# A change to a kernel

A Trainium2 kernel in Tile for eight cores. Each change is traced through the code before it is run; then its result is given, and at the end why.

## The inputs

From the reference program:

~~~python
D_MODEL = 1024
BATCH = 1
SEQ = 1024
DEPTH = 1
GRID_W = 64
CTX_LEN = 256
N_MOD = 6
EPS = 1e-6
NEG_INF = -1e30
HEAD_DIM = 64
NA_WIDTH = D_MODEL // 2
NA_HEADS = NA_WIDTH // HEAD_DIM
LRU_WIDTH = D_MODEL // 4
LRU_HEADS = 4
LRU_BLOCK = LRU_WIDTH // LRU_HEADS
SC_WIDTH = D_MODEL - NA_WIDTH - LRU_WIDTH
COL_Q = 0
COL_K = COL_Q + NA_WIDTH
COL_V = COL_K + NA_WIDTH
COL_RX = COL_V + NA_WIDTH
COL_RG = COL_RX + LRU_WIDTH
COL_SB = COL_RG + LRU_WIDTH
COL_SC = COL_SB + SC_WIDTH
COL_SX = COL_SC + SC_WIDTH
IN_WIDTH = COL_SX + SC_WIDTH
LRU_CONV = 4
LRU_CONV_LEFT = 2
RG_C = 8.0
SC_CONV = 3
SC_CONV_LEFT = 1
WIN_R = 8
WIN_C = 16
Q_COLS = 16
K_COLS = 32
N_EXPERTS = 16
N_GROUPS = 4
E_PER_GROUP = N_EXPERTS // N_GROUPS
TOP_K = 2
D_EXPERT = 512
kernel_name = 'hybrid_na_rglru_shortconv_moe_dit'
~~~

The reference program's inputs, by name, type and shape, before any split over the cores:

~~~text
x: bfloat16 [1, 1024, 1024]
c: bfloat16 [1, 1024]
ctx: bfloat16 [1, 256, 1024]
c_ctx: bfloat16 [1024]
w_ada: bfloat16 [1, 1024, 6144]
b_ada: bfloat16 [1, 6144]
norm_mix_g: bfloat16 [1, 1024]
w_in: bfloat16 [1, 1024, 2816]
lru_conv_w: bfloat16 [1, 4, 256]
lru_conv_b: bfloat16 [1, 256]
rg_w: bfloat16 [1, 2, 2, 4, 64, 64]
rg_b: bfloat16 [1, 2, 2, 256]
rg_lam: bfloat16 [1, 2, 256]
na_rpb: bfloat16 [1, 8, 15, 31]
sc_conv_w: bfloat16 [1, 3, 256]
sc_conv_b: bfloat16 [1, 256]
mix_out_g: bfloat16 [1, 1024]
w_out: bfloat16 [1, 1024, 1024]
norm_ffn_g: bfloat16 [1, 1024]
w_router: bfloat16 [1024, 16]
b_router: bfloat16 [16]
w_gate: bfloat16 [1, 16, 1024, 512]
w_up: bfloat16 [1, 16, 1024, 512]
w_down: bfloat16 [1, 16, 512, 1024]
final_g: bfloat16 [1024]
~~~

## The kernel

This version passes the check below. Parts that the changes do not touch are left out, as marked.

~~~python
import numpy as np
import ml_dtypes
import concourse.bass as bass
from concourse import mybir
from concourse.libnrt import PhysicalAddress, get_dma_mask_from_physical, logical_to_physical_core_id
A = mybir.AluOpType
F = mybir.ActivationFunctionType
X = mybir.AxisListType.X
bf = mybir.dt.bfloat16
f32 = mybir.dt.float32
f32r = mybir.dt.float32r
ALL = ("core_a", "core_b", "hbm")
G8 = [list(range(8))]
CAP = 40
ROUNDS = ((40, 16), (56, 40), (96, 40))
NEG = -1e30
NARM = 512
DBG = False
def input_shard_spec():
    return {
        "x": (None, ALL, None),
        "ctx": (None, ALL, None),
# ... lines 23 to 39 left out
COLCLS = [0, 1, 1, 2]
def _consts():
# ... lines 42 to 48 left out
    iota = np.tile(np.arange(1, CAP + 1), (128, 1))
# ... lines 50 to 60 left out
    for rh in range(2):
        for cb in (0, 1, 3):
            m = np.full((8, 16, 12, 32), NEG)
            for r_ in range(8):
                row = rh * 8 + 7 - r_
                r0 = min(max(row - 4, 0), 8)
                for c_ in range(16):
                    col = cb * 16 + 15 - c_
                    c0 = min(max(col - 8, 0), 48)
                    for j in range(12):
                        kr = rh * 4 + j
                        if r0 <= kr < r0 + 8:
                            lo = c0 - KC0[cb]
                            m[r_, c_, j, lo : lo + 16] = 0
            masks[:, rh * 3 + COLCLS[cb], :] = m.reshape(128, 384)
    return pack, b16(sel), b16(masks)
def kernel(tc, ins, outs):
    nc = tc.nc
    V, S, P, T, Y = nc.vector, nc.scalar, nc.gpsimd, nc.tensor, nc.sync
# ... lines 80 to 84 left out
    def dbg(name, ap, shape, dt):
        if DBG:
            d = nc.dram_tensor(name, list(shape), dt)
            Y.dma_start(out=d[:], in_=ap)
    with tc.sbuf_pool(name="per", bufs=1) as per, tc.psum_pool(name="ps", bufs=2) as ps:
        def mm():
            return ps.tile([128, 512], f32, tag="mm", name="mm")
        def big():
            return ps.tile([128, 1024], f32, tag="s", name="s")
        def tt():
            return ps.tile([128, 1024], bf, tag="t", name="t")
        def tf():
            return ps.tile([128, 512], f32, tag="t", name="tf")
        x_sb = per.tile([128, 1024], bf, name="x_sb")
        idt = per.tile([128, 128], bf, name="idt")
        pack = per.tile([128, pack_np.shape[1] - 128], bf, name="pack")
        wo = per.tile([128, 8, 1024], bf, name="wo")
        wg = per.tile([128, 2, 8, 512], bf, name="wg")
        wu0 = per.tile([128, 8, 512], bf, name="wu0")
        g2b = per.tile([128, 1024], f32, name="g2b")
        af = per.tile([128, 8], f32, name="af")
        sf = per.tile([128, 8], f32, name="sf")
        g5b = per.tile([128, 1024], bf, name="g5b")
        vT = per.tile([128, 64], f32, name="vT")
        vT2 = per.tile([128, 16], f32, name="vT2")
        mhalf = per.tile([128, 1], f32, name="mhalf")
        wrA = per.tile([128, 8, 16], f32, name="wrA")
        cb16 = per.tile([128, 16], f32, name="cb16")
        yr = per.tile([128, 8, 128], f32, name="yr")
# ... lines 114 to 119 left out
        identf = per.tile([128, 128], f32, name="identf")
        with tc.sbuf_pool(name="ea", bufs=1) as ea:
            with tc.sbuf_pool(name="e0", bufs=1) as e0:
                ctx_sb = e0.tile([32, 1024], bf, name="ctx_sb")
                vr = e0.tile([64, 128], bf, name="vr")
                vr2 = e0.tile([16, 128], bf, name="vr2")
                wi_raw = e0.tile([128, 2816], bf, name="wi_raw")
                wa = e0.tile([128, 2048], bf, name="wa")
                wa2 = e0.tile([128, 4096], bf, name="wa2")
                sel = ea.tile([128, 64], bf, name="sel")
                V.memset(vr[:], 0.0)
                rs = ea.tile([128, 2], f32, name="rs")
                V.memset(rs[:], 0.0)
                vrb = ea.tile([16, 128], bf, name="vrb")
                V.memset(vr2[:], 0.0)
                rb = ea.tile([1, 832], bf, name="rb")
# ... lines 136 to 153 left out
                rb_d = nc.dram_tensor("rb_d", [832], bf)
                Y.dma_start(out=rb_d[:].unsqueeze(0), in_=rb[:])
                tb = ea.tile([128, 6, 384], bf, name="tb")
# ... lines 157 to 161 left out
                rgw = ea.tile([128, 2, 2, 32], bf, name="rgw")
# ... lines 163 to 165 left out
                ms = ea.tile([128, 2], f32, name="ms")
                junk = e0.tile([128, 1024], bf, name="junk")
# ... lines 168 to 179 left out
                for h in range(2):
                    xs_ = e0.tile([128, 4, 160], bf, name=f"xs{h}")
# ... lines 182 to 184 left out
                    xT.append(ea.tile([128, 8, 640], bf, name=f"xr{h}"))
                def xk(k):
                    return xT[k // 4][:, :, (k % 4) * 160 : (k % 4) * 160 + 160]
                pv = tt()
                T.transpose(pv[:, 0:64], vr[:], ident[0:64, 0:64])
                V.tensor_copy(vT[:], pv[:, 0:64])
                th = ea.tile([128, 2], f32, name="th")
                condf = ea.tile([128, 2], f32, name="condf")
                cond = ea.tile([128, 2, 2], bf, name="cond")
# ... lines 194 to 201 left out
                msend = ea.tile([128, 32], f32, name="msend")
# ... lines 203 to 206 left out
                v2 = ea.tile([128, 16], f32, name="v2")
                V.tensor_copy(v2[:], pv[:, 0:16])
                V.tensor_copy(vT2[:], pv[:, 16:32])
                hb = ea.tile([64, 2], f32, name="hb")
                V.tensor_scalar(out=hb[:], in0=v2[0:64, 5:7], scalar1=0.5, scalar2=None, op0=A.mult)
                sp = ea.tile([64, 4], f32, name="sp")
# ... lines 213 to 218 left out
                sp4 = ea.tile([64, 1], f32, name="sp4")
                V.tensor_scalar(out=sp4[:], in0=sp[:, 3:4], scalar1=-4.0, scalar2=None, op0=A.mult)
                ws = e0.tile([128, 8, 384], bf, name="ws")
# ... lines 222 to 229 left out
                wr = e0.tile([128, 8, 384], bf, name="wr")
                mr = ea.tile([128, 8, 32], f32, name="mr")
                rsg = ea.tile([128, 8, 2], f32, name="rsg")
                with tc.collective(replica_groups=G8, shared_outs=[xT[0][:], xT[1][:], wr[:], mr[:], rsg[:]], sems=5) as cc:
                    AG = "R p f -> S p R f"
# ... lines 235 to 238 left out
                    i4 = cc.remote_dma_broadcast_einops(xT[1][:], xs[1][:].rearrange("p k t -> p (k t)"), remote_sem=cc.sems[4], repeat=AG)
                    cc.wait_inc(cc.sems[0], i0, acquire=[xT[0][:]])
                    cc.wait_inc(cc.sems[1], i1, acquire=[rsg[:]])
                    cc.wait_inc(cc.sems[2], i2, acquire=[mr[:]])
                    cc.wait_inc(cc.sems[3], i3, acquire=[wr[:]])
                    cc.wait_inc(cc.sems[4], i4, acquire=[xT[1][:]])
                rsr = ea.tile([128, 8, 160], f32, name="rsr")
                prs = [tf(), tf()]
# ... lines 247 to 251 left out
                m48 = ea.tile([128, 2, 48], f32, name="m48")
                mred = ea.tile([128, 32], f32, name="mred")
# ... lines 254 to 260 left out
                am = ea.tile([128, 2, 8], f32, name="am")
                shb = ea.tile([128, 2, 8, 2], bf, name="shb")
                V.scalar_tensor_tensor(out=am[:], in0=m48[:, :, 8:16], scalar=1.0, in1=vT[:, 56:64].unsqueeze(1).to_broadcast([128, 2, 8]), op0=A.add, op1=A.mult)
                V.tensor_copy(shb[:, :, :, 0], m48[:, :, 0:8])
                V.tensor_tensor(out=shb[:, :, :, 1], in0=m48[:, :, 0:8], in1=shb[:, :, :, 0], op=A.subtract)
                def gate(ap):
                    V.tensor_scalar(out=ap, in0=am[0 : ap.shape[0], 0, 0:1], scalar1=0.0, scalar2=None, op0=A.mult)
                mk = ea.tile([128, 6, 384], bf, name="mk")
# ... lines 269 to 285 left out
                wl = ea.tile([128, 2, 8, 384], bf, name="wl")
                wc = ea.tile([128, 2, 8, 256], bf, name="wc")
# ... lines 288 to 296 left out
            with tc.sbuf_pool(name="e1", bufs=1, reuse_waits="tile") as e1, tc.sbuf_pool(name="wk", bufs=2, reuse_waits="tile") as wk:
                Qhh = e1.tile([128, 8, 128], bf, name="Qhh")
                Qlo = e1.tile([128, 8, 128], bf, name="Qlo")
                Kst = e1.tile([128, 1280], bf, name="Kst")
                KW = e1.tile([128, 4, 16, 32], bf, name="KW")
                VW = e1.tile([64, 4, 16, 32], f32, name="VW")
                VTc = e1.tile([64, 256], f32, name="VTc")
                ones = e1.tile([128, 128], bf, name="ones")
                VO = e1.tile([128, 18, 128], f32, name="VO")
                P.memset(ones[:], 1.0)
                P.memset(VO[:, :, 64:128], 1.0)
                RXs = e1.tile([128, 1027], bf, name="RXs")
                RXc = e1.tile([128, 259], bf, name="RXc")
                gel = e1.tile([32, 1024], f32, name="gel")
                sb_ = e1.tile([32, 1024], f32, name="sb_")
                CX = e1.tile([32, 1026], f32, name="CX")
                ysend = e1.tile([128, 1024], f32, name="ysend")
                for t_, a, b in ((RXs, 0, 2), (RXs, 1026, 1027), (RXc, 0, 2), (RXc, 258, 259), (CX, 0, 1), (CX, 1025, 1026)):
                    P.memset(t_[:, a:b], 0.0)
                def proj(out, w, c0, c1, rhs):
                    for z in range(2):
                        for k in range(8):
                            T.matmul(out, lhsT=w[:, z, k, c0:c1], rhs=rhs(k), start=z == 0 and k == 0, stop=z == 1 and k == 7)
                def split(dst, src, bias):
                    S.activation(dst[64:128], src, F.Identity, bias=bias)
                    V.scalar_tensor_tensor(out=dst[0:64], in0=src, scalar=bias, in1=dst[64:128], op0=A.add, op1=A.subtract)
                def ksplit(t0, n, ut, bias):
                    S.activation(Kst[0:64, t0 : t0 + n], ut[0:64, 0:n], F.Identity, bias=bias)
                    V.scalar_tensor_tensor(out=Kst[64:128, t0 : t0 + n], in0=ut[0:64, 0:n], scalar=bias, in1=Kst[0:64, t0 : t0 + n], op0=A.add, op1=A.subtract)
                rsc = rsr[:, :, 128:160]
                def lat_mm(i, h):
                    pu = mm()
                    proj(pu[:], wl, i * 128, i * 128 + 128, lambda k: xk(k)[:, h * 4 : h * 4 + 4, 0:128])
                    return pu
                def lat(i, pus=None):
                    for h in range(2):
                        t0 = h * 512
                        pu = pus[h] if pus else lat_mm(i, h)
                        ut = wk.tile([128, 512], f32, name="ut")
# ... lines 336 to 375 left out
                msend2 = ea.tile([128, 32], f32, name="msend2")
                V.tensor_reduce(out=msend2[:], in_=pm[:, 0:64].rearrange("p (m a) -> p m a", a=2), axis=X, op=A.add)
                mr2 = ea.tile([128, 8, 32], f32, name="mr2")
                with tc.collective(replica_groups=G8, shared_outs=[mr2[:]], sems=1) as cc:
                    (recv,) = cc.sems
                    inc = cc.remote_dma_broadcast_einops(mr2[:], msend2[:], remote_sem=recv, repeat="R p f -> S p R f")
                    cc.wait_inc(recv, inc, acquire=[mr2[:]])
                bu = ea.tile([128, 5], f32, name="bu")
                bu2 = ea.tile([128, 5], f32, name="bu2")
# ... lines 385 to 390 left out
                ut = wk.tile([128, 512], f32, name="ut")
                V.tensor_tensor(out=ut[64:128, 0:256].rearrange("p (r t) -> p r t", t=32), in0=pu[64:128, 0:256].rearrange("p (r t) -> p r t", t=32), in1=rsc[64:128], op=A.mult)
                split(RXc[:, 2:258], ut[64:128, 0:256], bu[64:128, 4:5])
                diag = e1.tile([128, 4, 128], bf, name="diag")
                for k in range(4):
                    P.tensor_scalar(out=diag[:, k, :], in0=addi, scalar1=v2[:, k : k + 1], scalar2=None, op0=A.mult)
                rx = e1.tile([128, 1280], bf, name="rx")
# ... lines 398 to 403 left out
                bb = e1.tile([64, 1280], f32, name="bb")
                ti = e1.tile([64, 1280], f32, name="ti")
                tr = e1.tile([64, 1280], f32, name="tr")
                sq = e1.tile([64, 1280], f32, name="sq")
# ... lines 408 to 433 left out
                ut = wk.tile([128, 512], f32, name="ut")
# ... lines 435 to 450 left out
                def scores(i):
# ... lines 452 to 459 left out
                    nm = wk.tile([128, 1], f32, name="nm")
                    V.tensor_reduce(out=nm[:], in_=s[:, 256:896], axis=X, op=A.max, negate=True)
                    dg = wk.tile([128, 128], bf, name="dg")
                    V.tensor_scalar(out=dg[:], in0=ident, scalar1=nm[:], scalar2=None, op0=A.mult)
                    return dg
                def attend(i, dg, yp):
# ... lines 466 to 475 left out
                    pT = wk.tile([128, 640], f32, name="pT")
# ... lines 477 to 481 left out
                for i in range(8):
                    if i % 4 == 0:
                        yp = mm()
                    if i < 7:
                        dgs.append(scores(i + 1))
                    attend(i, dgs[i], yp)
                    rh, cb = i // 4, i % 4
                    y_ = yp[:, cb * 128 : cb * 128 + 128]
                    rc = wk.tile([64, 128], f32, name="rc")
                    V.reciprocal(rc[:], y_[64:128, :])
                    V.tensor_tensor(
                        out=ysend[0:64, rh * 512 : rh * 512 + 512].rearrange("p (r b c) -> p b r c", r=8, b=4)[:, cb],
                        in0=y_[0:64, ::-1].rearrange("p (r c) -> p r c", c=16),
                        in1=rc[:, ::-1].rearrange("p (r c) -> p r c", c=16),
# ... lines 496 to 499 left out
                hr = bb[0:32, 0:1024]
                S.copy(hr, hh[32:64, 256:1280][:, ::-1])
                P.tensor_tensor(out=hr, in0=hr, in1=hh[0:32, 256:1280], op=A.add)
                V.tensor_tensor(out=ysend[64:96, :], in0=hr, in1=gel[:], op=A.mult)
                sc = e1.tile([32, 1024], f32, name="sc")
                V.tensor_scalar(out=sc[:], in0=CX[:, 0:1024], scalar1=v2[0:32, 8:9], scalar2=v2[0:32, 11:12], op0=A.mult, op1=A.add)
                for k in (1, 2):
                    V.scalar_tensor_tensor(out=sc[:], in0=CX[:, k : k + 1024], scalar=v2[0:32, 8 + k : 9 + k], in1=sc[:], op0=A.mult, op1=A.add)
                V.tensor_tensor(out=ysend[96:128, :], in0=sc[:], in1=sb_[:], op=A.mult)
                dbg("d_ysend", ysend[:], [128, 1024], f32)
                with tc.collective(replica_groups=G8, shared_outs=[yr[:]], sems=1) as cc:
                    (recv,) = cc.sems
                    inc = cc.remote_dma_broadcast_einops(yr[:], ysend[:], remote_sem=recv, rearrange="R p (S f) -> S p R f")
                    cc.wait_inc(recv, inc, acquire=[yr[:]])
                mred2 = ea.tile([128, 32], f32, name="mred2")
                V.tensor_reduce(out=mred2[:], in_=mr2[:].rearrange("p r c -> p c r"), axis=X, op=A.add)
                V.tensor_tensor(out=m48[:, 0, 16:48], in0=mred2[:], in1=vT[:, 24:56], op=A.add)
                m48b = ea.tile([128, 8], bf, name="m48b")
                V.tensor_copy(m48b[:], m48[:, 0, 40:48])
                V.tensor_copy(sf[:], m48[:, 0, 24:32])
                for ci, dst in enumerate((g2b, g5b)):
                    pr = big()
                    for k in range(8):
                        if ci == 0:
                            T.matmul(pr[:, k * 128 : k * 128 + 128], lhsT=m48[:, 0, 16 + k : 17 + k].to_broadcast([128, 128]), rhs=identf[:], start=True, stop=True)
                        else:
                            T.matmul(pr[:, k * 128 : k * 128 + 128], lhsT=m48b[:, k : k + 1].to_broadcast([128, 128]), rhs=ident, start=True, stop=True)
                    for h in range(2):
                        S.copy(dst[:, h * 512 : h * 512 + 512], pr[:, h * 512 : h * 512 + 512])
            V.tensor_copy(wo[:, 0, 0:1], bu[:, 0:1])
            V.tensor_copy(wu0[:, 0, 0:1], bu[:, 0:1])
            for j in range(2):
                V.tensor_copy(wg[:, j, 0, 0:1], bu[:, 0:1])
            for (a, n, lo) in ((0, 64, 0), (64, 32, 512), (96, 32, 768)):
                Y.dma_start(out=wo[a : a + n], in_=ins["w_out"][0, lo : lo + 8 * n].rearrange("(r p) d -> p r d", p=n))
            for j in range(2):
                Y.dma_start(out=wg[:, j], in_=ins["w_gate"][0, j].rearrange("(k p) n -> p k n", p=128))
                if j == 0:
                    Y.dma_start(out=wu0[:], in_=ins["w_up"][0, 0].rearrange("(k p) n -> p k n", p=128))
            wrb = ea.tile([128, 8, 16], bf, name="wrb")
            wrf = ea.tile([128, 8, 16], f32, name="wrf")
            Y.dma_start(out=wrb[:], in_=ins["w_router"][:].rearrange("(k p) e -> p k e", p=128))
            P.tensor_copy(wrf[:], wrb[:])
            V.scalar_tensor_tensor(out=af[:], in0=m48[:, 0, 32:40], scalar=1.0, in1=vT2[:, 0:8], op0=A.add, op1=A.mult)
            P.tensor_tensor(out=wrA[:], in0=wrf[:], in1=af[:].unsqueeze(2).to_broadcast([128, 8, 16]), op=A.mult)
            brt = ea.tile([1, 16], bf, name="brt")
            Y.dma_start(out=brt[:], in_=ins["b_router"][:].unsqueeze(0))
            pcr = mm()
            for k in range(8):
                T.matmul(pcr[0:1, 0:16], lhsT=m48[:, 0, 24 + k : 25 + k], rhs=wrf[:, k, :], start=k == 0, stop=k == 7)
            crow = ea.tile([1, 16], f32, name="crow")
            V.tensor_tensor(out=crow[:], in0=pcr[0:1, 0:16], in1=brt[:], op=A.add)
            onesf = ea.tile([1, 128], f32, name="onesf")
            V.memset(onesf[:], 1.0)
            pcr2 = mm()
            T.matmul(pcr2[:, 0:16], lhsT=onesf[:], rhs=crow[:], start=True, stop=True)
            V.tensor_copy(cb16[:], pcr2[:, 0:16])
        with tc.sbuf_pool(name="la", bufs=1, reuse_waits="tile") as la, tc.sbuf_pool(name="lw", bufs=2, reuse_waits="tile") as lw:
            wd = la.tile([128, 8, 1024], bf, name="wd")
            wu1 = la.tile([128, 8, 512], bf, name="wu1")
            fgb = la.tile([128, 1024], bf, name="fgb")
            for ap in (wu1[:, 0, 0:1], wd[:, 0, 0:1], wd[:, 4, 0:1], fgb[:, 0:1]):
                V.tensor_scalar(out=ap, in0=yr[:, 0, 0:1], scalar1=0.0, scalar2=None, op0=A.mult)
            Y.dma_start(out=wu1[:], in_=ins["w_up"][0, 1].rearrange("(k p) n -> p k n", p=128))
            for j in range(2):
                Y.dma_start(out=wd[:, 4 * j : 4 * j + 4], in_=ins["w_down"][0, j].rearrange("(k p) n -> p k n", p=128))
            Y.dma_start(out=fgb[:], in_=ins["final_g"][:].partition_broadcast(128))
            y2 = la.tile([128, 8, 128], f32r, name="y2")
            grpf = la.tile([128, 128], f32r, name="grpf")
            P.tensor_copy(grpf[:], grp)
            S.activation(y2[:, 0:4], yr[:, 0:4], F.Square)
            V.tensor_tensor(out=y2[:, 4:8], in0=yr[:, 4:8], in1=yr[:, 4:8], op=A.mult)
            pg = mm()
            for r in range(8):
                T.matmul(pg[:, 0:128], lhsT=grpf[:], rhs=y2[:, r, :], start=r == 0, stop=r == 7)
            rg = la.tile([128, 128], f32, name="rg")
            V.tensor_scalar(out=rg[:], in0=pg[:, 0:128], scalar1=1e-6, scalar2=None, op0=A.add)
            S.activation(rg[:], rg[:], F.Sqrt)
            warm = la.tile([128, 1], f32, name="warm")
            S.activation(warm[:], rg[:, 0:1], F.Exp, scale=0.0)
            V.reciprocal(rg[:], rg[:])
            yh = la.tile([128, 2, 8, 128], bf, name="yh")
            yf = la.tile([128, 8, 128], f32, name="yf")
            for r in range(8):
                V.scalar_tensor_tensor(out=yf[:, r, :], in0=yr[:, r, :], scalar=vT2[:, 8 + r : 9 + r], in1=rg[:], op0=A.mult, op1=A.mult)
                S.copy(yh[:, 0, r, :], yf[:, r, :])
                V.tensor_tensor(out=yh[:, 1, r, :], in0=yf[:, r, :], in1=yh[:, 0, r, :], op=A.subtract)
            x1 = la.tile([128, 1024], f32, name="x1")
            st = la.tile([128, 12], f32, name="st")
            jk = la.tile([128, 1024], bf, name="jk")
            x1T = la.tile([128, 1024], f32, name="x1T")
            pieces = ((0, 512), (512, 256), (768, 256))
            for i, (o, w_) in enumerate(pieces):
                o_ = slice(o, o + w_)
                po = mm()
                for r in range(8):
                    for z in range(2):
                        T.matmul(po[:, 0:w_], lhsT=yh[:, z, r, :], rhs=wo[:, r, o_], start=z == 0 and r == 0, stop=z == 1 and r == 7)
                V.tensor_tensor(out=x1[:, o_], in0=po[:, 0:w_], in1=g2b[:, o_], op=A.mult)
                V.tensor_tensor(out=x1[:, o_], in0=x1[:, o_], in1=x_sb[:, o_], op=A.add)
                S.activation(jk[:, o_], x1[:, o_], F.Square, accum_out=st[:, 8 + i : 9 + i])
                px = tf()
                for k in range(w_ // 128):
                    T.transpose(px[:, k * 128 : k * 128 + 128], x1[:, o + k * 128 : o + k * 128 + 128], identf[:])
                (V.tensor_copy if i == 2 else S.copy)(x1T[:, o_], px[:, 0:w_])
            dbg("d_x1", x1[:], [128, 1024], f32)
            V.tensor_reduce(out=st[:, 0:1], in_=st[:, 8:11], axis=X, op=A.add)
            V.tensor_scalar(out=st[:, 1:2], in0=st[:, 0:1], scalar1=1 / 1024, scalar2=1e-6, op0=A.mult, op1=A.add)
            P.tensor_tensor(out=st[:, 1:2], in0=st[:, 1:2], in1=mhalf[:], op=A.pow)
            pl = big()
            for k in range(8):
                T.matmul(pl[:, 0:16], lhsT=x1T[:, k * 128 : k * 128 + 128], rhs=wrA[:, k, :], start=k == 0, stop=k == 7)
            lg = la.tile([128, 4, 4], f32, name="lg")
            lgv = lg[:].rearrange("p a b -> p (a b)")
            V.scalar_tensor_tensor(out=lgv, in0=pl[:, 0:16], scalar=st[:, 1:2], in1=cb16[:], op0=A.mult, op1=A.add)
            h2 = la.tile([128, 1024], bf, name="h2")
            P.tensor_scalar(out=h2[:], in0=x1[:], scalar1=st[:, 1:2], scalar2=None, op0=A.mult)
            dbg("d_lg", lgv, [128, 16], f32)
            V.tensor_reduce(out=st[:, 2:3], in_=lgv, axis=X, op=A.max, negate=True)
            ex = la.tile([128, 4, 4], f32, name="ex")
            S.activation(ex[:].rearrange("p a b -> p (a b)"), lgv, F.Exp, bias=st[:, 2:3])
            m1 = la.tile([128, 4], f32, name="m1")
            m2 = la.tile([128, 4], f32, name="m2")
            e2 = la.tile([128, 4, 4], f32, name="e2")
            es = la.tile([128, 4, 4], f32, name="es")
            gs = la.tile([128, 4], f32, name="gs")
            sl = la.tile([128, 4, 4], f32, name="sl")
            wt = la.tile([128, 4, 4], f32, name="wt")
            V.tensor_reduce(out=m1[:], in_=lg[:], axis=X, op=A.max)
            V.tensor_tensor(out=e2[:], in0=lg[:], in1=m1[:].unsqueeze(2).to_broadcast([128, 4, 4]), op=A.is_equal)
            V.scalar_tensor_tensor(out=e2[:], in0=e2[:], scalar=NEG, in1=lg[:], op0=A.mult, op1=A.add)
            V.tensor_reduce(out=m2[:], in_=e2[:], axis=X, op=A.max)
            V.tensor_tensor(out=sl[:], in0=lg[:], in1=m2[:].unsqueeze(2).to_broadcast([128, 4, 4]), op=A.is_ge)
            V.tensor_tensor(out=es[:], in0=ex[:], in1=sl[:], op=A.mult)
            V.tensor_reduce(out=gs[:], in_=es[:], axis=X, op=A.add)
            V.tensor_reduce(out=st[:, 3:4], in_=gs[:], axis=X, op=A.max)
            V.tensor_scalar(out=gs[:], in0=gs[:], scalar1=st[:, 3:4], scalar2=None, op0=A.is_ge)
            slb = la.tile([128, 16], bf, name="slb")
            slb3 = slb[:].rearrange("p (a b) -> p a b", a=4)
            V.tensor_tensor(out=slb3, in0=sl[:], in1=gs[:].unsqueeze(2).to_broadcast([128, 4, 4]), op=A.mult)
            pp_ = mm()
            T.matmul(pp_[:, 0:16], lhsT=upper, rhs=slb[:], start=True, stop=True)
            p1 = la.tile([128, 16], bf, name="p1")
            V.scalar_tensor_tensor(out=p1[:], in0=pp_[:, 0:16], scalar=1.0, in1=slb[:], op0=A.add, op1=A.mult)
            def dispatch(pb, n):
                D = []
                for h in range(2):
                    D_ = la.tile([128, 8, n], bf, name=f"D{h}")
                    V.tensor_tensor(
                        out=D_[:],
                        in0=iota[:, 0:n].unsqueeze(1).to_broadcast([128, 8, n]),
                        in1=pb[:, h * 8 : h * 8 + 8].unsqueeze(2).to_broadcast([128, 8, n]),
                        op=A.is_equal,
                    )
                    D.append(D_)
                return D
# ... lines 656 to 659 left out
            onesb = la.tile([128, 128], bf, name="onesb")
# ... lines 661 to 663 left out
            cm = la.tile([128, 1], f32, name="cm")
            V.tensor_reduce(out=cm[:], in_=pcn[:, 0:16], axis=X, op=A.max)
            cmr = la.tile([128, 8], f32, name="cmr")
            cmi = la.tile([128, 1], mybir.dt.int32, name="cmi")
            def moe_send(base, n, with_counts):
                if base:
                    pb1 = la.tile([128, 16], bf, name="pb1")
                    V.tensor_scalar(out=pb1[:], in0=p1[:], scalar1=-float(base), scalar2=None, op0=A.add)
                    D = dispatch(pb1, n)
                else:
                    D = D_first
                xg = []
                for hf in range(2):
                    xd = la.tile([128, 8, 4, 2 * n], bf, name=f"xd{hf}")
                    for d4 in range(4):
                        dt_ = hf * 4 + d4
                        pd = (mm(), big())
                        for h in range(2):
                            T.matmul(pd[h][:, 0 : 8 * n], lhsT=h2[:, dt_ * 128 : dt_ * 128 + 128], rhs=D[h][:], start=True, stop=True)
                        for h in range(2):
                            src = pd[h][:, 0 : 8 * n].rearrange("p (s f) -> p s f", s=4)
                            dst = xd[:, h * 4 : h * 4 + 4, d4, :]
                            if h == 0:
                                V.tensor_scalar(out=dst, in0=src, scalar1=af[:, dt_ : dt_ + 1], scalar2=sf[:, dt_ : dt_ + 1], op0=A.mult, op1=A.add)
                            else:
                                S.activation(dst, src, F.Identity, bias=sf[:, dt_ : dt_ + 1], scale=af[:, dt_ : dt_ + 1])
                    xg_ = la.tile([128, 8, 8 * n], bf, name=f"xg{hf}")
                    outs_ = [xg_[:]] + ([cmr[:]] if with_counts and hf == 0 else [])
                    with tc.collective(replica_groups=G8, shared_outs=outs_, sems=len(outs_)) as cc:
                        inc = cc.remote_dma_broadcast_einops(xg_[:], xd[:].rearrange("p s d f -> p s (d f)"), remote_sem=cc.sems[0], rearrange="R p S f -> S p R f")
                        if len(outs_) > 1:
                            inc2 = cc.remote_dma_broadcast_einops(cmr[:].unsqueeze(2), cm[:], remote_sem=cc.sems[1], repeat="R p f -> S p R f")
                        cc.wait_inc(cc.sems[0], inc, acquire=[xg_[:]])
                        if len(outs_) > 1:
                            cc.wait_inc(cc.sems[1], inc2, acquire=[cmr[:]])
                    xg.append(xg_)
                return xg, D
            def moe_weights(n, D, wt_, x=""):
                tiles = [(o, min(16, n - o)) for o in range(0, n, 16)]
                nt = len(tiles)
                Wt = la.tile([128, 2 * nt, 128], bf, name=f"Wt{x}")
                for j in range(2):
                    pw = tt()
                    Dw = la.tile([128, 8 * n], bf, name=f"Dw{j}")
                    for (o, z) in tiles:
                        for h in range(2):
                            P.tensor_tensor(
# ... lines 711 to 714 left out
                            )
                    for t, (o, z) in enumerate(tiles):
                        T.transpose(pw[0 : 8 * z, t * 128 : t * 128 + 128], Dw[:, 8 * o : 8 * o + 8 * z], ident)
                        V.tensor_copy(Wt[0 : 8 * z, j * nt + t, :], pw[0 : 8 * z, t * 128 : t * 128 + 128])
                return Wt, tiles
            def moe_expert(j, n, xg, tiles, x=""):
                nt = len(tiles)
                hid = la.tile([128, 4, 8 * n], bf, name=f"hid{j}")
                for m in range(4):
                    pgu = big()
                    for w_, o in ((wg[:, j], 0), ((wu0, wu1)[j], 512)):
                        for k in range(8):
                            d0 = (k % 4) * 2 * n + j * n
                            T.matmul(pgu[:, o : o + 8 * n], lhsT=w_[:, k, m * 128 : m * 128 + 128], rhs=xg[k // 4][:, :, d0 : d0 + n], start=k == 0, stop=k == 7)
                    sg = lw.tile([128, 8 * n], bf, name="sg")
                    S.activation(sg[:], pgu[:, 0 : 8 * n], F.Silu)
                    for (o, z) in tiles:
                        V.tensor_tensor(
                            out=hid[:, m, 8 * o : 8 * o + 8 * z].rearrange("p (r s) -> p r s", r=8),
                            in0=sg[:].rearrange("p (r s) -> p r s", r=8)[:, :, o : o + z],
                            in1=pgu[:, 512 : 512 + 8 * n].rearrange("p (r s) -> p r s", r=8)[:, :, o : o + z],
                            op=A.mult,
                        )
                ye = la.tile([128, nt, 1024], bf, name=f"ye{j}")
                for t, (o, z) in enumerate(tiles):
                    for h in range(2):
                        pq = mm()
                        for m in range(4):
                            T.matmul(pq[0 : 8 * z, :], lhsT=hid[:, m, 8 * o : 8 * o + 8 * z], rhs=wd[:, j * 4 + m, h * 512 : h * 512 + 512], start=m == 0, stop=m == 3)
                        V.tensor_tensor(out=ye[0 : 8 * z, t, h * 512 : h * 512 + 512], in0=pq[0 : 8 * z, :], in1=g5b[0 : 8 * z, h * 512 : h * 512 + 512], op=A.mult)
                yg_ = la.tile([128, nt, 1024], bf, name=f"yg{j}{x}")
                nf = n // 16
                with tc.collective(replica_groups=G8, shared_outs=[yg_[:]], sems=1) as cc:
                    (recv,) = cc.sems
                    inc = cc.remote_dma_broadcast_einops(
                        yg_[:, 0:nf].rearrange("p t d -> p (t d)"), ye[:, 0:nf].rearrange("p t d -> p (t d)"), remote_sem=recv, rearrange="R (S a) f -> S (R a) f"
                    )
                    if n % 16:
                        q = 8 * (n % 16)
                        inc = inc + cc.remote_dma_broadcast_einops(yg_[0:q, nf], ye[0:q, nf], remote_sem=recv, rearrange="R (S a) f -> S (R a) f")
                    cc.wait_inc(recv, inc, acquire=[yg_[:]])
                return yg_
            def moe_combine(j, yg, Wt, tiles):
                nt = len(tiles)
                pf = big()
                for h in range(2):
                    for t in range(nt):
                        q = 8 * tiles[t][1]
                        T.matmul(pf[:, h * 512 : h * 512 + 512], lhsT=Wt[0:q, j * nt + t, :], rhs=yg[0:q, t, h * 512 : h * 512 + 512], start=t == 0, stop=t == nt - 1)
                return pf
            def add(pf):
                for h in range(2):
                    V.tensor_tensor(out=x1[:, h * 512 : h * 512 + 512], in0=pf[:, h * 512 : h * 512 + 512], in1=x1[:, h * 512 : h * 512 + 512], op=A.add)
            def moe_extra(rounds):
                base, n = rounds[0]
                xg, D = moe_send(base, n, False)
                Wx, tx = moe_weights(n, D, wtv, "x")
                for j in range(2):
                    add(moe_combine(j, moe_expert(j, n, xg, tx, "x"), Wx, tx))
                if rounds[1:]:
                    with tc.If(peak > rounds[1][0]):
                        moe_extra(rounds[1:])
            wtv = wt[:].rearrange("p a b -> p (a b)")
            xg, D = moe_send(0, CAP, True)
            wt2 = la.tile([128, 16], f32, name="wt2")
            one = la.tile([128, 1], f32, name="one")
            V.tensor_reduce(out=cmi[:], in_=cmr[:], axis=X, op=A.max)
            V.tensor_scalar(out=one[:], in0=cmr[:, 0:1], scalar1=0.0, scalar2=1.0, op0=A.mult, op1=A.add)
            V.tensor_scalar(out=wt2[:], in0=wtv, scalar1=one[:], scalar2=None, op0=A.mult)
            tiles = [(o, min(16, CAP - o)) for o in range(0, CAP, 16)]
            yg0 = moe_expert(0, CAP, xg, tiles)
            Wt, tiles = moe_weights(CAP, D, wt2[:])
            yg1 = moe_expert(1, CAP, xg, tiles)
            add(moe_combine(0, yg0, Wt, tiles))
            peak = nc.values_load(cmi[0:1, 0:1], min_val=0, max_val=128, skip_runtime_bounds_check_because="a count of 128 tokens")
            def finish():
                pf = moe_combine(1, yg1, Wt, tiles)
                st2 = la.tile([128, 4], f32, name="st2")
                x2 = la.tile([128, 1024], f32, name="x2")
                for h in range(2):
                    o_ = slice(h * 512, h * 512 + 512)
                    V.tensor_tensor(out=x2[:, o_], in0=pf[:, o_], in1=x1[:, o_], op=A.add)
                    S.activation(jk[:, o_], x2[:, o_], F.Square, accum_out=st2[:, h : h + 1])
                    (P, V)[h].tensor_tensor(out=x1[:, o_], in0=x2[:, o_], in1=fgb[:, o_], op=A.mult)
                V.tensor_tensor(out=st2[:, 2:3], in0=st2[:, 0:1], in1=st2[:, 1:2], op=A.add)
                V.tensor_scalar(out=st2[:, 2:3], in0=st2[:, 2:3], scalar1=1 / 1024, scalar2=1e-6, op0=A.mult, op1=A.add)
                P.tensor_tensor(out=st2[:, 2:3], in0=st2[:, 2:3], in1=mhalf[:], op=A.pow)
                ob = [la.tile([128, 256], bf, name=f"ob{q}") for q in range(4)]
                for q in range(4):
                    o_ = slice(q * 256, q * 256 + 256)
                    if q % 2 == 0:
                        V.tensor_scalar(out=ob[q][:], in0=x1[:, o_], scalar1=st2[:, 2:3], scalar2=None, op0=A.mult)
                    else:
                        S.activation(ob[q][:], x1[:, o_], F.Copy, scale=st2[:, 2:3])
                oe = [la.tile([128, 7, 256], bf, name=f"oe{q}") for q in range(4)]
                rows = outs[0][0].rearrange("(r p) d -> p r d", p=128)
                with tc.collective(replica_groups=G8, shared_outs=[t[:] for t in oe], sems=4) as cc:
                    for arm in tc.SwitchCoreId([mybir.EngineType.Pool, mybir.EngineType.SP], n=NARM):
                        rank = arm.logical % 8
                        root = logical_to_physical_core_id(arm.logical - rank, arm.node_id_4)
                        dst = PhysicalAddress.from_phys(root, node_id=arm.node_id_4)
                        mask = lambda core: get_dma_mask_from_physical(core, root)
                        if rank:
                            for q in range(4):
                                cc.remote_dma(oe[q][:, rank - 1, :], ob[q][:], remote_sem=cc.sems[q], pid=dst.pnc, routing_id=dst.rid, dma_engine_mask=mask(arm.pa.phys))
                        else:
                            chip = [logical_to_physical_core_id(arm.logical + r, arm.node_id_4) for r in range(1, 8)]
                            cc.wait_entry_barrier(synchronizes=[oe[0][:]])
                            for q in range(4):
                                Y.dma_start(out=rows[:, 0, q * 256 : q * 256 + 256], in_=ob[q][:])
                            for q in range(4):
                                cc.wait_inc(cc.sems[q], sum(mask(c).bit_count() for c in chip), acquire=[oe[q][:]])
                                Y.dma_start(out=rows[:, 1:8, q * 256 : q * 256 + 256], in_=oe[q][:])
            with tc.If(peak > CAP, preferred_fallthrough_block=False) as branch:
# ... lines 829 to 833 left out
~~~

## The check

Each version is built for the chip and then run in the instruction-level simulator with its race detector on. The run must end, and the outputs must be finite and agree with the reference within bounds. A version can fail by a data race, a semaphore race, a deadlock, NaN or inf, wrong values, a read of memory that it has not written, or a refusal by the build. The simulator fills memory that was never written with NaN and refuses most reads of bytes that still belong to an earlier tile. Tile gives a tile its slot at its first write; tiles of one tag take their slots in the order in which the code first writes them, while other ready work may be reordered; a deadlock over slots is found when the kernel is built.

## Change 1, to the kernel above

~~~diff
--- before.py
+++ after.py
@@ -95,6 +95,10 @@
             return ps.tile([128, 1024], bf, tag="t", name="t")
         def tf():
             return ps.tile([128, 512], f32, tag="t", name="tf")
+        def keep_clock(lhsT, n):
+            pk = mm()
+            for _ in range(n):
+                T.matmul(pk[0:16, :], lhsT=lhsT, rhs=wo[:, 0, 0:512], start=True, stop=True)
         x_sb = per.tile([128, 1024], bf, name="x_sb")
         idt = per.tile([128, 128], bf, name="idt")
         pack = per.tile([128, pack_np.shape[1] - 128], bf, name="pack")
@@ -511,6 +515,9 @@
                     (recv,) = cc.sems
                     inc = cc.remote_dma_broadcast_einops(yr[:], ysend[:], remote_sem=recv, rearrange="R p (S f) -> S p R f")
                     cc.wait_inc(recv, inc, acquire=[yr[:]])
+                wb1 = ea.tile([128, 16], bf, name="wb1")
+                P.tensor_copy(wb1[:], ysend[:, 0:16])
+                keep_clock(wb1[:], 8)
                 mred2 = ea.tile([128, 32], f32, name="mred2")
                 V.tensor_reduce(out=mred2[:], in_=mr2[:].rearrange("p r c -> p c r"), axis=X, op=A.add)
                 V.tensor_tensor(out=m48[:, 0, 16:48], in0=mred2[:], in1=vT[:, 24:56], op=A.add)
@@ -572,16 +579,19 @@
             pg = mm()
             for r in range(8):
                 T.matmul(pg[:, 0:128], lhsT=grpf[:], rhs=y2[:, r, :], start=r == 0, stop=r == 7)
-            rg = la.tile([128, 128], f32, name="rg")
-            V.tensor_scalar(out=rg[:], in0=pg[:, 0:128], scalar1=1e-6, scalar2=None, op0=A.add)
-            S.activation(rg[:], rg[:], F.Sqrt)
-            warm = la.tile([128, 1], f32, name="warm")
-            S.activation(warm[:], rg[:, 0:1], F.Exp, scale=0.0)
-            V.reciprocal(rg[:], rg[:])
+            rg = la.tile([128, 3, 128], f32, name="rg")
+            V.tensor_scalar(out=rg[:, 0], in0=pg[:, 0:128], scalar1=1e-6, scalar2=None, op0=A.add)
+            S.activation(rg[:, 1], rg[:, 0], F.Sqrt)
+            V.reciprocal(rg[:, 2], rg[:, 1])
+            warm = la.tile([128, 16], bf, name="warm")
+            S.activation(warm[:], rg[:, 0, 0:16], F.Exp, scale=0.0)
+            wb2 = la.tile([128, 16], bf, name="wb2")
+            P.tensor_copy(wb2[:], rg[:, 0, 0:16])
+            keep_clock(wb2[:], 7)
             yh = la.tile([128, 2, 8, 128], bf, name="yh")
             yf = la.tile([128, 8, 128], f32, name="yf")
             for r in range(8):
-                V.scalar_tensor_tensor(out=yf[:, r, :], in0=yr[:, r, :], scalar=vT2[:, 8 + r : 9 + r], in1=rg[:], op0=A.mult, op1=A.mult)
+                V.scalar_tensor_tensor(out=yf[:, r, :], in0=yr[:, r, :], scalar=vT2[:, 8 + r : 9 + r], in1=rg[:, 2], op0=A.mult, op1=A.mult)
                 S.copy(yh[:, 0, r, :], yf[:, r, :])
                 V.tensor_tensor(out=yh[:, 1, r, :], in0=yf[:, r, :], in1=yh[:, 0, r, :], op=A.subtract)
             x1 = la.tile([128, 1024], f32, name="x1")
@@ -601,7 +611,7 @@
                 px = tf()
                 for k in range(w_ // 128):
                     T.transpose(px[:, k * 128 : k * 128 + 128], x1[:, o + k * 128 : o + k * 128 + 128], identf[:])
-                (V.tensor_copy if i == 2 else S.copy)(x1T[:, o_], px[:, 0:w_])
+                S.copy(x1T[:, o_], px[:, 0:w_])
             dbg("d_x1", x1[:], [128, 1024], f32)
             V.tensor_reduce(out=st[:, 0:1], in_=st[:, 8:11], axis=X, op=A.add)
             V.tensor_scalar(out=st[:, 1:2], in0=st[:, 0:1], scalar1=1 / 1024, scalar2=1e-6, op0=A.mult, op1=A.add)
@@ -609,6 +619,9 @@
             pl = big()
             for k in range(8):
                 T.matmul(pl[:, 0:16], lhsT=x1T[:, k * 128 : k * 128 + 128], rhs=wrA[:, k, :], start=k == 0, stop=k == 7)
+            wb3 = la.tile([128, 16], bf, name="wb3")
+            S.copy(wb3[:], x1T[:, 1008:1024])
+            keep_clock(wb3[:], 7)
             lg = la.tile([128, 4, 4], f32, name="lg")
             lgv = lg[:].rearrange("p a b -> p (a b)")
             V.scalar_tensor_tensor(out=lgv, in0=pl[:, 0:16], scalar=st[:, 1:2], in1=cb16[:], op0=A.mult, op1=A.add)
@@ -720,12 +733,7 @@
             def moe_expert(j, n, xg, tiles, x=""):
                 nt = len(tiles)
                 hid = la.tile([128, 4, 8 * n], bf, name=f"hid{j}")
-                for m in range(4):
-                    pgu = big()
-                    for w_, o in ((wg[:, j], 0), ((wu0, wu1)[j], 512)):
-                        for k in range(8):
-                            d0 = (k % 4) * 2 * n + j * n
-                            T.matmul(pgu[:, o : o + 8 * n], lhsT=w_[:, k, m * 128 : m * 128 + 128], rhs=xg[k // 4][:, :, d0 : d0 + n], start=k == 0, stop=k == 7)
+                def hidden(m, pgu):
                     sg = lw.tile([128, 8 * n], bf, name="sg")
                     S.activation(sg[:], pgu[:, 0 : 8 * n], F.Silu)
                     for (o, z) in tiles:
@@ -735,6 +743,16 @@
                             in1=pgu[:, 512 : 512 + 8 * n].rearrange("p (r s) -> p r s", r=8)[:, :, o : o + z],
                             op=A.mult,
                         )
+                for mp in ((0, 1), (2, 3)):
+                    pgus = [big() for m in mp]
+                    for kh in range(2):
+                        for m, pgu in zip(mp, pgus):
+                            for w_, o in ((wg[:, j], 0), ((wu0, wu1)[j], 512)):
+                                for k in range(4 * kh, 4 * kh + 4):
+                                    d0 = (k % 4) * 2 * n + j * n
+                                    T.matmul(pgu[:, o : o + 8 * n], lhsT=w_[:, k, m * 128 : m * 128 + 128], rhs=xg[kh][:, :, d0 : d0 + n], start=k == 0, stop=k == 7)
+                    for m, pgu in zip(mp, pgus):
+                        hidden(m, pgu)
                 ye = la.tile([128, nt, 1024], bf, name=f"ye{j}")
                 for t, (o, z) in enumerate(tiles):
                     for h in range(2):
@@ -742,29 +760,33 @@
                         for m in range(4):
                             T.matmul(pq[0 : 8 * z, :], lhsT=hid[:, m, 8 * o : 8 * o + 8 * z], rhs=wd[:, j * 4 + m, h * 512 : h * 512 + 512], start=m == 0, stop=m == 3)
                         V.tensor_tensor(out=ye[0 : 8 * z, t, h * 512 : h * 512 + 512], in0=pq[0 : 8 * z, :], in1=g5b[0 : 8 * z, h * 512 : h * 512 + 512], op=A.mult)
-                yg_ = la.tile([128, nt, 1024], bf, name=f"yg{j}{x}")
                 nf = n // 16
-                with tc.collective(replica_groups=G8, shared_outs=[yg_[:]], sems=1) as cc:
-                    (recv,) = cc.sems
-                    inc = cc.remote_dma_broadcast_einops(
-                        yg_[:, 0:nf].rearrange("p t d -> p (t d)"), ye[:, 0:nf].rearrange("p t d -> p (t d)"), remote_sem=recv, rearrange="R (S a) f -> S (R a) f"
-                    )
-                    if n % 16:
-                        q = 8 * (n % 16)
-                        inc = inc + cc.remote_dma_broadcast_einops(yg_[0:q, nf], ye[0:q, nf], remote_sem=recv, rearrange="R (S a) f -> S (R a) f")
-                    cc.wait_inc(recv, inc, acquire=[yg_[:]])
-                return yg_
+                q = 8 * (n % 16)
+                yg_ = [la.tile([128, nf, 1024], bf, name=f"yg{j}{x}")]
+                if q:
+                    yg_.append(la.tile([q, 1, 1024], bf, name=f"yt{j}{x}"))
+                with tc.collective(replica_groups=G8, shared_outs=[t[:] for t in yg_], sems=len(yg_)) as cc:
+                    inc = [
+                        cc.remote_dma_broadcast_einops(
+                            yg_[0][:].rearrange("p t d -> p (t d)"), ye[:, 0:nf].rearrange("p t d -> p (t d)"), remote_sem=cc.sems[0], rearrange="R (S a) f -> S (R a) f"
+                        )
+                    ]
+                    if q:
+                        inc.append(cc.remote_dma_broadcast_einops(yg_[1][:, 0], ye[0:q, nf], remote_sem=cc.sems[1], rearrange="R (S a) f -> S (R a) f"))
+                    for c_, t in enumerate(yg_):
+                        cc.wait_inc(cc.sems[c_], inc[c_], acquire=[t[:]])
+                return [yg_[0][:, t] for t in range(nf)] + ([yg_[1][:, 0]] if q else [])
             def moe_combine(j, yg, Wt, tiles):
                 nt = len(tiles)
-                pf = big()
-                for h in range(2):
-                    for t in range(nt):
-                        q = 8 * tiles[t][1]
-                        T.matmul(pf[:, h * 512 : h * 512 + 512], lhsT=Wt[0:q, j * nt + t, :], rhs=yg[0:q, t, h * 512 : h * 512 + 512], start=t == 0, stop=t == nt - 1)
+                pf = [mm(), mm()]
+                for t in range(nt):
+                    q = 8 * tiles[t][1]
+                    for h in range(2):
+                        T.matmul(pf[h][:], lhsT=Wt[0:q, j * nt + t, :], rhs=yg[t][0:q, h * 512 : h * 512 + 512], start=t == 0, stop=t == nt - 1)
                 return pf
             def add(pf):
                 for h in range(2):
-                    V.tensor_tensor(out=x1[:, h * 512 : h * 512 + 512], in0=pf[:, h * 512 : h * 512 + 512], in1=x1[:, h * 512 : h * 512 + 512], op=A.add)
+                    V.tensor_tensor(out=x1[:, h * 512 : h * 512 + 512], in0=pf[h][:], in1=x1[:, h * 512 : h * 512 + 512], op=A.add)
             def moe_extra(rounds):
                 base, n = rounds[0]
                 xg, D = moe_send(base, n, False)
@@ -789,14 +811,14 @@
             peak = nc.values_load(cmi[0:1, 0:1], min_val=0, max_val=128, skip_runtime_bounds_check_because="a count of 128 tokens")
             def finish():
                 pf = moe_combine(1, yg1, Wt, tiles)
-                st2 = la.tile([128, 4], f32, name="st2")
+                st2 = la.tile([128, 8], f32, name="st2")
                 x2 = la.tile([128, 1024], f32, name="x2")
-                for h in range(2):
-                    o_ = slice(h * 512, h * 512 + 512)
-                    V.tensor_tensor(out=x2[:, o_], in0=pf[:, o_], in1=x1[:, o_], op=A.add)
-                    S.activation(jk[:, o_], x2[:, o_], F.Square, accum_out=st2[:, h : h + 1])
-                    (P, V)[h].tensor_tensor(out=x1[:, o_], in0=x2[:, o_], in1=fgb[:, o_], op=A.mult)
-                V.tensor_tensor(out=st2[:, 2:3], in0=st2[:, 0:1], in1=st2[:, 1:2], op=A.add)
+                for i, (o, w_) in enumerate(pieces):
+                    o_ = slice(o, o + w_)
+                    V.tensor_tensor(out=x2[:, o_], in0=pf[o // 512][:, o % 512 : o % 512 + w_], in1=x1[:, o_], op=A.add)
+                    S.activation(jk[:, o_], x2[:, o_], F.Square, accum_out=st2[:, 4 + i : 5 + i])
+                    (P, V, V)[i].tensor_tensor(out=x1[:, o_], in0=x2[:, o_], in1=fgb[:, o_], op=A.mult)
+                V.tensor_reduce(out=st2[:, 2:3], in_=st2[:, 4:7], axis=X, op=A.add)
                 V.tensor_scalar(out=st2[:, 2:3], in0=st2[:, 2:3], scalar1=1 / 1024, scalar2=1e-6, op0=A.mult, op1=A.add)
                 P.tensor_tensor(out=st2[:, 2:3], in0=st2[:, 2:3], in1=mhalf[:], op=A.pow)
                 ob = [la.tile([128, 256], bf, name=f"ob{q}") for q in range(4)]
~~~

### Trace

1. Hunks in diff order.
- `keep_clock(lhsT, n)`: takes one `mm()` slot and issues n matmuls into `pk[0:16, :]` with `rhs=wo[:, 0, 0:512]`.
- After the `yr` collective: new `wb1` in `ea`, a Pool copy from `ysend`, and `keep_clock(wb1[:], 8)`.
- `rg` becomes [128, 3, 128], `warm` becomes a bf16 [128, 16], `wb2` is new, `keep_clock(wb2[:], 7)` is added, and `yf` reads `rg[:, 2]`.
- The `x1T` copy is always on ScalarE.
- `wb3` comes from `x1T[:, 1008:1024]`, followed by `keep_clock(wb3[:], 7)`.
- `moe_expert`: two `big()` tiles are open at a time, with k split in halves `kh`.
- `yg_` splits into a full-tile part and a tail `yt`, with one semaphore each.
- `moe_combine` returns two `mm()` tiles; `add` and `finish` follow it. `st2` becomes 8 wide.

2. Operand legality in `keep_clock`. lhsT is bf16 [128, 16] and rhs is bf16 [128, 512], so the output is 16 partitions × 512 fp32, 2048 bytes, exactly one bank. The Trainium skill's PSUM page allows up to 512 fp32 columns in one bank. Each matmul has start and stop set, so each overwrites. All writes are on TensorE, where the TensorE page states that matmuls start and complete in program order. `pk` has no reader, so its slot is free once its last matmul completes. The instruction itself is legal.

3. Who writes `wo[:, 0, 0:512]` before the first call? `wo` is declared as `per.tile([128, 8, 1024], bf, name="wo")`. The printed writers are `V.tensor_copy(wo[:, 0, 0:1], bu[:, 0:1])` and the three loads `Y.dma_start(out=wo[a : a + n], in_=ins["w_out"]...)`. Both stand at the indentation of the `ea` block, after the `e1`/`wk` block closes.
The first call `keep_clock(wb1[:], 8)` is inside that `e1` block, right after `cc.wait_inc(recv, inc, acquire=[yr[:]])` and before `mred2`. In code order it reads `wo` before any printed write: 128 partitions × 512 bf16 elements, with not even column 0 set.

4. Could the scheduler move the load ahead of that read? Dependencies are taken in the order of the code. The read comes first, so the later copy and DMAs are ordered behind it as write after read. The DMA is also behind the `wo[:, 0, 0:1]` copy. No printed edge brings weights to the first call, and a tile gets its slot only at its first write, which here is later than the read. Even with a fixed address the bytes would be the NaN fill.
Could a left-out line initialise `wo`? Lines 114 to 119, 136 to 153 and others are not printed, so this cannot be excluded. The printed code loads `wo` in full at the later place, over partitions 0–63, 64–95 and 96–127, and no printed line suggests an earlier fill. The finding is a read of unwritten bytes at the first of eight matmuls.

5. Does it matter that `pk` is never read? No value flows to an output, so the outputs would stay finite. The check, however, names a read of memory that the version has not written as a failure in itself. The discard does not cure the read.

6. `wb1` as lhsT: `ysend` is written over partitions 0–63, 64–95 and 96–127 before the collective. `P.tensor_copy(wb1[:], ysend[:, 0:16])` reads SBUF only, and the outgoing remote DMA also only reads `ysend`. That side closes.

7. Second and third calls. They come after the `wo` loads in code order, so the read waits for those DMAs.
- `wb2` copies `rg[:, 0, 0:16]`, written by the `tensor_scalar`.
- `wb3` copies the last 16 columns of `x1T`, written by the `i == 2` copy covering 768–1023.
- `Sqrt` writes `rg[:, 1]`, `reciprocal` writes `rg[:, 2]`, and `yf` reads `rg[:, 2]` as [128, 128].
- `warm` is never consumed and reads written data.
These close.

8. Expert accumulation. At n = 40 the gate output is columns 0–319 (first bank of `pgu`) and the up output is 512–831 (second bank). For kh = 0, m = 0, gate runs k = 0..3 with start at k = 0; then up, then m = 1. The kh = 1 pass runs k = 4..7 with stop at 7. Four groups are open at once; do their starts clear each other? Two `pgu` tiles × two banks give four separate banks, and the PSUM page limits the clear to the bank written.
Slots: tag `s` has two, and pair (2, 3) first writes after `hidden(0)` and `hidden(1)` have been emitted, so their readers precede it. `xg[kh]` equals the former `xg[k // 4]`. No cycle appears.

9. PSUM total: `mm` takes 2 × 1 bank, `s` 2 × 2 and `t` 2 × 1, so 8 banks, unchanged.

10. Return tiles. At n = 40, nf = 2 and q = 64: `yg` is [128, 2, 1024] and `yt` is [64, 1, 1024], the old three rows of 2 KiB per partition. The tail has S = 8 and a = 8, so 64 rows fit. At n = 16, q = 0, so there is one tile and one semaphore. Each destination has its own semaphore and its own `inc`, and each wait acquires its own tile. The list has nf + 1 = 3 entries, matching `tiles` (16, 16, 8). Closed.

11. Combine and finish. `pf[h]` is written as pf[0], pf[1] for t = 0, 1, 2, with start at 0 and stop at 2, in two separate banks and two `mm` slots. `finish` uses `pf[o // 512][:, o % 512 : ...]`: pieces (0, 512) give pf[0] 0–511, (512, 256) give pf[1] 0–255, and (768, 256) give pf[1] 256–511. Accumulators land in `st2[:, 4]` to `st2[:, 6]`, and the reduction reads 4:7. In its multiply Pool touches only SBUF operands (`x2`, `fgb`, `x1`). Closed.

12. Weighing. The MoE, combine and rms edits trace clean. The first `keep_clock` reads `wo` ahead of its first printed write, on every schedule, since code order fixes the dependency. The forecast is a failure by reading unwritten memory. The remaining doubt is an unseen earlier write of `wo`.

Verdict before the run: it reads memory that it has not written, or goes out of bounds (chance of passing: 10 in 100).

### Result

The version read memory that it had not written, or went out of bounds.

~~~text
concourse.bass_interp.WorkerFailure: Worker process crashed during simulation: 1 (exit code 1), 2 (exit code 1), 3 (exit code 1), 4 (exit code 1), 6 (exit code 1), 7 (exit code 1), 8 (exit code 1)
Worker 1 raised RuntimeError: Attempt to read data for sbuf tensor wo_105 (id: 9) accessed memory that's uninitialized
(The other workers' errors are in this exception's `raised`, and on stderr.)
~~~

## Trying a fix

Step 3 of the trace found this fault. Worker 1's uninitialized sbuf tensor `wo_105` (id: 9) is the `wo` that `keep_clock(wb1[:], 8)` streams as `rhs=wo[:, 0, 0:512]`. The repair needs a [128, 512] bf16 operand already written there; `x_sb` is one.

~~~diff
--- before.py
+++ after.py
@@ -99,5 +99,5 @@
             pk = mm()
             for _ in range(n):
-                T.matmul(pk[0:16, :], lhsT=lhsT, rhs=wo[:, 0, 0:512], start=True, stop=True)
+                T.matmul(pk[0:16, :], lhsT=lhsT, rhs=x_sb[:, 0:512], start=True, stop=True)
         x_sb = per.tile([128, 1024], bf, name="x_sb")
         idt = per.tile([128, 128], bf, name="idt")
~~~

The kernel reads all of `x_sb` for `x1`, and no line printed between the first `keep_clock` call and that read writes it, nor does a left-out line stand there, so its load comes earlier. All three calls then read written bytes of the same shape and dtype. No tile or count is added. The risk is a later fault that the crash hid, in the split `yg`/`yt` collective or the `mm` slots; both trace clean. Chance of passing: 88 in 100.

The patched version passed the check.

The run confirms that `x_sb[:, 0:512]` is written before all three calls and that the rest of change 1 passes with it; the patched version was not run on a chip. The patch cures the fault. The only order it adds is that the calls wait for the write of `x_sb`, which stands earlier in the code; the loads of `wo` no longer wait for the first call's reads. It gives up nothing that the change set out to do. The later two calls, which traced clean on `wo`, could have kept it had the operand been passed per call. The load of `x_sb` stands in left-out lines; that it comes early was inferred from printed reads.

## Why change 1 failed

The deciding rule is the check's own: a plain matmul's read of bytes that the version has not written fails, whether or not its result is used. Tile takes dependencies in code order, so a load that stands later is ordered behind the read and cannot serve it. Before the change the first printed reader of `wo` was the `x1` matmul with `rhs=wo[:, r, o_]`, which stands after the copy and the three loads.

On a chip only the checker objects. The products go to `pk[0:16, :]`, which no line reads, and every matmul has `start=True`, so a later tile in that bank whose first matmul also starts afresh overwrites them. The later loads of `wo` are ordered behind the read, so the weights would be intact (not run).

The trace in hindsight. The forecast was right, by the real cause. Steps 3 and 4 decided it, and both hold.

The recounted numbers hold: 8 PSUM banks; four accumulation groups in four separate banks; 2 + 1 result tiles at n = 40 with a 64-row tail; accumulators in columns 4 to 6 of `st2`.

Step 4 left open an initialisation of `wo` in left-out lines; the message settles that the bytes read were not all written. It shows that the read itself was refused, with no NaN value reported. No second fault showed: the patched version keeps the expert, combine and `finish` edits, which the pass supports in the simulator.

To carry over. When a helper that only keeps an engine busy borrows an existing tile as operand, check for every call that writes covering all the bytes it reads stand earlier in the code than that call, even if the result is discarded.
